# A change to a kernel

A Trainium2 kernel in raw Bass. Each change is traced through the code before it is run; then its result is given, and at the end why.

## The inputs

From the reference program:

~~~python
D_MODEL = 1024
BATCH = 1
SEQ = 512
DEPTH = 2
DEC_BATCH = 1
DEC_SEQ = 2048
PAST_LEN = 128
H_A = 6
HEAD_A = 64
A_W = H_A * HEAD_A
LORA_W = 64
LORA_A = 64
DECAY_SCALE = math.exp(-0.5)
H_B = 6
D_NOPE = 64
D_ROPE = 32
D_QK = D_NOPE + D_ROPE
D_V = 64
B_W = H_B * D_V
Q_RANK = 192
KV_RANK = 128
ROPE_THETA = 10000.0
Q_BLOCK = 128
C_GROUPS = 4
C_W = 256
C_GW = C_W // C_GROUPS
CHUNK = 128
D_MIX = A_W + B_W + C_W
CONV_W = 3
A_CONV_COLS = 3 * A_W + 2 * LORA_W + 2 * LORA_A
IN_COLS = A_CONV_COLS + A_W + Q_RANK + KV_RANK + D_ROPE + B_W + 3 * C_W
NORM_EPS = 1e-6
GN_EPS = 64e-5
kernel_name = "hybrid_rwkv7_mla_gmlp_encoder"
_drawn_inputs = setup_inputs
def setup_inputs(seed: int = 0) -> dict:
    key = jax.random.key(seed)
    ks = jax.random.split(key, 32)
    n = lambda i, shape: jax.random.normal(ks[i], shape, jnp.float32)
    D = D_MODEL
    conv_base = jnp.array([0.25, 1.0, 0.25], jnp.float32)[None, :, None]
    return {
        'x_prompt': n(0, (BATCH, SEQ, D)),
        'x_sample': n(1, (DEC_BATCH, DEC_SEQ, D)),
        'c_prompt': n(2, (BATCH, D)),
        'c_sample': n(3, (DEC_BATCH, D)),
        'norm_w': 1.0 + 0.02 * n(4, (DEPTH, D)),
        'ada_w': n(5, (DEPTH, D, 3 * D)) * (0.5 * D ** -0.5),
        'ada_b': 0.1 * n(6, (DEPTH, 3 * D)),
        'w_in': n(7, (DEPTH, D, IN_COLS)) * D ** -0.5,
        'conv_a': conv_base + 0.1 * n(8, (DEPTH, CONV_W, A_CONV_COLS)),
        'decay_w0': 0.5 * n(9, (DEPTH, 2, A_W)),
        'decay_up': n(10, (DEPTH, 2, LORA_W, A_W)) * (0.5 * LORA_W ** -0.5),
        'iclr_a0': 0.5 * n(11, (DEPTH, 2, A_W)),
        'iclr_up': n(12, (DEPTH, 2, LORA_A, A_W)) * (0.5 * LORA_A ** -0.5),
        'k_k': 0.85 + 0.05 * n(13, (DEPTH, A_W)),
        'k_a': 1.0 + 0.05 * n(14, (DEPTH, A_W)),
        'r_k': 0.1 * n(15, (DEPTH, H_A, HEAD_A)),
        'gn_w': 1.0 + 0.02 * n(16, (DEPTH, A_W)),
        'gn_b': 0.02 * n(17, (DEPTH, A_W)),
        'q_norm_w': 1.0 + 0.02 * n(18, (DEPTH, Q_RANK)),
        'w_uq': n(19, (DEPTH, Q_RANK, H_B * D_QK)) * Q_RANK ** -0.5,
        'kv_norm_w': 1.0 + 0.02 * n(20, (DEPTH, KV_RANK)),
        'w_ukv': n(21, (DEPTH, KV_RANK, H_B * (D_NOPE + D_V))) * KV_RANK ** -0.5,
        'qk_q_norm_w': 1.0 + 0.02 * n(22, (DEPTH, D_QK)),
        'qk_k_norm_w': 1.0 + 0.02 * n(23, (DEPTH, D_QK)),
        'sgu_ln_w': 1.0 + 0.02 * n(24, (DEPTH, C_W)),
        'sgu_ln_b': 0.02 * n(25, (DEPTH, C_W)),
        'w_s': n(26, (DEPTH, C_GROUPS, CHUNK, CHUNK)) * (0.5 * CHUNK ** -0.5),
        'b_s': 1.0 + 0.1 * n(27, (DEPTH, C_GROUPS, CHUNK)),
        'w_out': n(28, (DEPTH, D_MIX, D)) * D_MIX ** -0.5,
    }
def setup_inputs(seed=0):
    import zlib
    import numpy as np
    out = dict(_drawn_inputs(seed))
    spreads = {}
    factors = {'norm_w': 3.784,
     'decay_up': 3.206,
     'k_k': 200.0,
     'k_a': 3.819,
     'gn_w': 187.608,
     'gn_b': 190.743,
     'q_norm_w': 26.461,
     'w_uq': 3.477,
     'kv_norm_w': 29.683,
     'qk_q_norm_w': 29.965,
     'qk_k_norm_w': 27.729,
     'sgu_ln_w': 52.528,
     'sgu_ln_b': 48.112,
     'b_s': 12.842}
    for name, (base, spread) in spreads.items():
        noise = np.random.default_rng([zlib.crc32(name.encode()), seed]).standard_normal(out[name].shape)
        drawn = base * np.exp(spread * noise) if base else spread * noise
        out[name] = __import__('jax').numpy.asarray(drawn.astype(out[name].dtype))
    for name, factor in factors.items():
        out[name] = (out[name] * factor).astype(out[name].dtype)
    return out
~~~

## The kernel

This version passes the check below. Parts that the changes do not touch are left out, as marked.

~~~python
import itertools
import math
from contextlib import ExitStack, contextmanager
import numpy as np
import concourse.bass as bass
from concourse import mybir
F32 = mybir.dt.float32
ALU = mybir.AluOpType
ACT = mybir.ActivationFunctionType
AX = mybir.AxisListType
P = 128
D = 1024
KD = D // P
T0, T1 = 512, 2048
T = T0 + T1
# ... lines 16 to 18 left out
NT = T // P
LAYERS = 2
HA, DH = 6, 64
BA = HA * DH // P
CH = 64
NCONV = 11
NFB = NCONV + BA
WF = NFB * P
DECAY = math.exp(-0.5)
HB, DQK, DN, DR, DV = 6, 96, 64, 32, 64
QR, KVR = 192, 128
CW, CG, CGW = 256, 4, 64
Z_CQ, Z_CKV, Z_KR, Z_GB, Z_U, Z_V, Z_GC, WT = 0, 192, 320, 352, 736, 992, 1248, 1504
SUB = 32
SCW = BA * 4 * CH
# ... lines 34 to 43 stand in the diff
    def add(self, label, engine):
        self.n[engine] += 1
        self.at[label] = len(self.order)
        self.order.append((engine, self.n[engine]))
# ... lines 48 to 58 left out
def stage(nc, names):
    with ExitStack() as ctx:
        sems = [ctx.enter_context(nc.semaphore(f"{n}_{next(STAGES)}")) for n in names.split()]
        with nc.Block() as block:
            yield (block, *sems)
        for s in sems:
            nc.sync.sem_clear(s)
        nc.all_engine_barrier()
class Chain:
    def __init__(self, eng, sem):
        self.eng, self.sem, self.n = eng, sem, 0
# ... lines 70 to 73 left out
    def wait(self, n=None):
        self.eng.wait_ge(self.sem, self.n if n is None else n)
def build(nc, d):
    ctx = ExitStack()
    with ctx:
        def sb(name, shape, c=ctx):
            return c.enter_context(nc.sbuf_tensor(name, shape, F32))
        ps = ctx.enter_context(nc.psum_tensor("ps", [P, 8, 512], F32))
        kc = sb("kc", [P, K_ALL])
# ... lines 83 to 102 left out
def modulation_products(pe, ps, ada, sg, k):
    for b in range(2):
        for c in range(2):
            at = 512 * (2 * b + c)
            last = pe.matmul(ps[64 * c:64 * c + 2, BANK_M + b, :], sg[:, k, :], ada[:, at:at + 512], start=(k == 0), stop=(k == KD - 1))
    return last
def modulation_turned(pe, ps, rows, ident):
    for b in range(2):
        for m in range(4):
            for c in range(2):
                half, at = slice(64 * c, 64 * c + 2), 2 * (4 * b + m)
                last = pe.transpose(ps[:, BANK_M + c, at:at + 2], rows[half, 512 * b + m * P:512 * b + (m + 1) * P], ident[half, 64 * c:64 * c + 2])
    return last
def modulation_columns(v, ps, col, amod, summed):
    made = ps[:, BANK_M:BANK_M + 2, 0:16].rearrange("p c (b m s) -> p b s c m", b=2, s=2)
    column = lambda at: col[:, at:at + KD].rearrange("p (c m) -> p c m", c=2).unsqueeze(1).to_broadcast([P, 2, 2, 4])
    scale, shift = (amod[:, :, n, :].rearrange("p s (c m) -> p s c m", c=2) for n in range(2))
# ... lines 120 to 123 left out
def feature_projection(l, wf, wt, wt_in, cols, sg, nc, d, ps, kc, col, amod, eps, ident):
    NS, NO = 4, 4
    blocks = list(range(NFB))
    uses = Uses()
    order = []
# ... lines 129 to 146 left out
    with ExitStack() as ctx:
        def sb(name, shape):
            return ctx.enter_context(nc.sbuf_tensor(f"feat{l}_" + name, shape, F32))
# ... lines 150 to 161 left out
        with stage(nc, "x_in zeroed square_sums roots normed filled act_out dve_out edges centre tapped conv kept0 kept1 o0 o1 o2 o3 g0 g1 first0 first1 first2 first3 "
# ... lines 163 to 166 left out
            kept, o_sent, g_sent = (kept0, kept1), (o0, o1, o2, o3), (g0, g1)
# ... lines 168 to 402 left out
def token_projection(l, wt, wt_in, nc, d, ps, kc, col, amod, eps, ident):
    NC8 = G // CH
    NB, NH = 3, 3
    HALF = (slice(0, CH), slice(CH, P))
# ... lines 407 to 416 left out
        for pair in range(2):
# ... lines 418 to 437 left out
    with ExitStack() as ctx:
        def sb(name, shape):
            return ctx.enter_context(nc.sbuf_tensor(f"prep{l}_" + name, shape, F32))
# ... lines 441 to 462 left out
        with stage(nc, "up h_in0 h_in1 h_in2 rk_in0 rk_in1 val_in low_in ga_in z_filled z_out piece_sent0 piece_sent1 piece_sent2 "
# ... lines 464 to 760 left out
            def _(v):
# ... lines 762 to 764 left out
                def scaled(kind, a, b):
                    for p in range(2):
                        out_ = sc[:, p::2, :, slot_of(kind, p), :].rearrange("p c m t -> p m c t")
# ... lines 768 to 781 left out
                def direction(g, e):
                    at, before = (1, 0) if e == 0 else (0, 1)
# ... lines 784 to 806 left out
                def solve(g):
                    v.wait_ge(m_in, 16 * 2 * (g + 1))
                    if g:
                        v.wait_ge(x_sent, 16 * 2 * g)
                        v.wait_ge(turned, g)
                    ch.link(v.tensor_scalar(Z[:, :, :], M[:, :, :], -1.0, None, ALU.mult))
                    ch.wait()
                    flat = Z[:, :, :].rearrange("p i c -> p (i c)")
                    for h in range(2):
                        ch.link(v.memset(flat[:, SUB * h:SUB * h + 65 * (SUB - 1) + 1:65], 1.0))
                    Mh = M[:, :, :].rearrange("p i (h c) -> p i h c", h=2)
                    Zh = Z[:, :, :].rearrange("p i (h c) -> p i h c", h=2)
                    for j in range(1, SUB - 1):
                        n = SUB - 1 - j
                        t = prod[:, 0:2 * n * j].rearrange("p (i h c) -> p i h c", i=n, h=2)
                        ch.wait()
                        ch.link(v.tensor_tensor(t, Mh[:, j + 1:SUB, :, j:j + 1].to_broadcast([NP, n, 2, j]),
                                                Zh[:, j:j + 1, :, 0:j].to_broadcast([NP, n, 2, j]), ALU.mult))
                        ch.wait()
                        last = v.tensor_tensor(Zh[:, j + 1:SUB, :, 0:j], Zh[:, j + 1:SUB, :, 0:j], t, ALU.subtract)
                        if j < SUB - 2:
                            ch.link(last)
                        else:
                            last.then_inc(solved, 1)
# ... lines 831 to 834 left out
                for g in range(NG):
# ... lines 836 to 844 left out
                    for m in range(BA):
                        u = ("bonus", g, m)
                        v.wait_ge(filled, uses.ready(u))
                        v.tensor_tensor(val[:, m, :], ps[:, uses.bank(u), :], val[:, m, :], ALU.mult).then_inc(dve_out, 1)
                    decay_sums(g, 0)
                    for m in range(BA):
                        u = ("inv", g, m)
                        v.wait_ge(filled, uses.ready(u))
                        v.tensor_tensor(kk[:, m, :], ps[:, uses.bank(u), :], kk[:, m, :], ALU.mult).then_inc(dve_out, 1)
                    v.wait_ge(dve_out, 2 * BA * (g + 1))
# ... lines 855 to 860 left out
                    if g:
                        solve(g - 1)
                    direction(g, 1)
                solve(NG - 1)
# ... lines 865 to 871 stand in the diff
        return q if e == 0 else NT - 1 - q
# ... lines 873 to 931 stand in the diff
        wuq = sb("wuq", [P, 2, HB * DQK])
        wkv = sb("wkv", [P, HB * (DN + DV)])
        wr = sb("wr", [P, 2, 2, DR])
        tw = sb("tw", [P, 2, 2, HB, DR])
# ... lines 936 to 942 left out
        va = sb("va", [P, HB, DV + 1])
        work = sb("work", [P, NH2 * DQK])
        qT = sb("qT", [DQK, NH2, P])
        sq = work[:, :].rearrange("p (h f) -> p h f", f=DQK)
# ... lines 947 to 955 stand in the diff
            o_sent = (o_sent0, o_sent1)
            emptied = {"act": act_out, "dve": dve_out}
            def wait_for(eng, *label):
                name, n = emptied_by[label]
                eng.wait_ge(emptied[name], n)
            def wait_pe(eng, *label):
                eng.wait_ge(filled, at[label] + 1)
            @block.sync
            def _(sp):
                def load_rows(q):
                    toks = [slice(tile(q, e) * P, (tile(q, e) + 1) * P) for e in range(2)]
                    for e in range(2):
                        for p in range(2):
                            at = (2 * tile(q, e) + p) * SCW
                            sp.dma_start(src[q % 3][:, e, :, 6 * p:6 * p + 4, :].rearrange("p m k t -> p m (k t)"),
                                         d["sc"][e * P:(e + 1) * P, at:at + SCW].rearrange("p (m k) -> p m k", m=BA)).then_inc(rows_in[q % 3], 16)
                    for e in range(2):
                        sp.dma_start(src[q % 3][:, e, :, 4:6, :].rearrange("p m k t -> p m (k t)"), d["zf"][2 * BA * P:3 * BA * P, toks[e].start + 2:toks[e].stop + 2].rearrange("(m p) t -> p m t", p=P)).then_inc(rows_in[q % 3], 16)
                def load_blocks(q):
                    for s in range(2):
                        for p in range(2):
                            e = p ^ s
                            t0 = tile(q, e) * P + CH * p
                            for kind in range(2):
# ... lines 980 to 987 stand in the diff
                    sp.dma_start(rope[:, q % 2, :], d["rope"][rows, :]).then_inc(z_in[q % 2], 16)
                def store_keys(q):
                    wait_for(sp, "QK", q, 1)
                    sp.dma_start(d["qkt"].rearrange("(h f) t -> f h t", f=DQK)[:, :, q * P:(q + 1) * P], qT[:, :, :]).then_inc(qk_sent, 16)
                def store_values(q):
                    wait_for(sp, "QKV", q, 1)
                    sp.dma_start(d["va"][q * P:(q + 1) * P, :], va[:, :, :].rearrange("p h c -> p (h c)")).then_inc(va_sent, 16)
                def store_out(q):
                    wait_for(sp, "O", q)
                    for s in range(2):
# ... lines 998 to 1007 stand in the diff
                    w0 = R_QKW + side * DQK + DN
                    sp.dma_start(wr[:, 0, side, :], d["rows"][l:l + 1, w0:w0 + DR].to_broadcast([P, DR])).then_inc(loaded, 16)
                load_rows(1)
# ... lines 1011 to 1029 stand in the diff
                store_keys(last_q)
                sp.wait_ge(o_sent0, 64 * (NT // 2))
                sp.wait_ge(o_sent1, 64 * (NT // 2))
                sp.wait_ge(va_sent, 16 * NT)
                sp.wait_ge(qk_sent, 16 * NT)
            @block.gpsimd
            def _(p):
                def spread_blocks(q):
# ... lines 1038 to 1063 stand in the diff
                    if q:
                        p.wait_ge(rotated, q)
                    for n in range(2):
                        angle = rope[:, q % 2, n * DR:(n + 1) * DR].unsqueeze(1).unsqueeze(1).to_broadcast([P, 2, HB, DR])
# ... lines 1068 to 1074 left out
                def head_roots(q):
                    p.wait_ge(summed, q + 1)
                    p.tensor_scalar(sn[:, 1, :], sn[:, 0, :], 1e-6, None, ALU.add).then_inc(roots, 1)
                    p.wait_ge(roots, 2 * q + 1)
# ... lines 1079 to 1086 stand in the diff
                p.tensor_scalar(signed[:, :, 0, :], turned[:, :, 1, :], -1.0, None, ALU.mult).then_inc(weighted, 1)
                p.tensor_copy(signed[:, :, 1, :], turned[:, :, 0, :]).then_inc(weighted, 1)
                p.wait_ge(weighted, 2)
                for q in range(NT):
                    weighted_tables(q)
                    if q + 1 < NT:
# ... lines 1093 to 1099 stand in the diff
                def head_squares(q):
                    a.wait_ge(rope_keys, q + 1)
                    wait_for(a, "QKV", q, 1)
                    if q:
                        a.wait_ge(rotated, q)
                    a.activation(sq, qks[q % 2][:, :, :], ACT.Square, scale=DQK ** -0.5).then_inc(squared, 1)
# ... lines 1106 to 1112 left out
                a.wait_ge(zeroed, 3)
                c_squares(0)
                for u in order:
# ... lines 1116 to 1119 left out
                    b1 = ps[:, bank_of[u], :]
                    if name == "T":
                        (m,) = rest
                        if q >= 2:
# ... lines 1124 to 1131 stand in the diff
                        a.activation(kv[q % 2][:, :, :, :].rearrange("p s h i -> p s (h i)"), pair(u, HA * CH), ACT.Copy).then_inc(act_out, 1)
                    elif name == "U0":
                        if q:
# ... lines 1135 to 1148 stand in the diff
                                c_squares(q + 1)
                    elif name == "C":
                        if q:
                            wait_pe(a, "QKV", q - 1, 1)
                        else:
                            a.wait_ge(zeroed, 3)
                        a.activation(cT[:, 0, :], b1[:, 0:P], ACT.Copy, scale=col[:, C_QN:C_QN + 1])
                        a.activation(cT[0:QR - P, 1, :], b1[0:QR - P, P:2 * P], ACT.Copy, scale=col[0:QR - P, C_QN + 1:C_QN + 2])
                        a.activation(cT[:, 2, :], b1[:, 2 * P:3 * P], ACT.Copy, scale=col[:, C_KVN:C_KVN + 1]).then_inc(act_out, 1)
                    elif name == "QKV":
# ... lines 1159 to 1162 left out
                        if n == 0:
                            if q >= 2:
                                wait_pe(a, "QK", q - 2, 1)
                            a.activation(qk[:, 0:HB, :].rearrange("p (n h) f -> p n (h f)", n=2), pair(u, 3 * DQK), ACT.Copy, scale=rq).then_inc(act_out, 1)
                        else:
# ... lines 1168 to 1171 left out
                            a.activation(qk[:, HB:NH2, 0:DN].rearrange("p (n h) f -> p n h f", n=2), b[:, :, :, 0:DN], ACT.Copy, scale=rkv).then_inc(act_out, 1)
                    elif name == "QK":
# ... lines 1174 to 1176 left out
                        a.activation(qT[:, HB * n:HB * (n + 1), :].rearrange("p (k h) t -> p k (h t)", k=2), pair(u, 3 * P)[0:DQK, :, :], ACT.Copy,
                                     scale=col[0:DQK, C_QKW + n:C_QKW + n + 1]).then_inc(act_out, 1)
            @block.vector
            def _(v):
# ... lines 1181 to 1184 left out
                def shared_keys(q):
                    v.wait_ge(z_in[q % 2], 32 * (q // 2 + 1))
                    if q >= 2:
                        wait_pe(v, "QK", q - 2, 1)
                    v.tensor_copy(qks[q % 2][:, HB:NH2, DN:DQK], zb[:, q % 2, Z_KR:Z_KR + DR].unsqueeze(1).to_broadcast([P, HB, DR])).then_inc(rope_keys, 1)
# ... lines 1190 to 1192 left out
                def scale_heads(q):
                    v.wait_ge(roots, 2 * q + 2)
                    qk = qks[q % 2]
                    ch.link(v.tensor_tensor(qk[:, :, :], qk[:, :, :], sn[:, 0, :].unsqueeze(2).to_broadcast([P, NH2, DQK]), ALU.mult))
                def rotate(q):
                    part = qks[q % 2][:, :, DN:DQK]
                    turned = part.rearrange("p h (x f) -> p h x f", x=2)[:, :, ::-1, :]
                    v.wait_ge(tables, q + 1)
                    ch.wait()
                    sides = lambda n: tw[:, n, :, :, :].rearrange("p s h f -> p (s h) f")
                    v.tensor_tensor(rt[:, 0, :, :], part, sides(0), ALU.mult)
                    ch.link(v.tensor_tensor(rt[:, 1, :, :].rearrange("p h (x f) -> p h x f", x=2), turned,
                                            sides(1).rearrange("p h (x f) -> p h x f", x=2), ALU.mult))
                    ch.wait()
                    v.tensor_tensor(part, rt[:, 0, :, :], rt[:, 1, :, :], ALU.add).then_inc(rotated, 1)
                for u in order:
# ... lines 1209 to 1212 left out
                    b = ps[:, bank_of[u], :]
                    if name == "A":
                        (m,) = rest
                        if q >= 2:
# ... lines 1217 to 1233 stand in the diff
                        (s,) = rest
                        n = 2 * q + s
                        old, new = (S[k % 4][:, :, :, :] for k in (n, n + 1))
                        if n:
                            wait_for(v, "S", (n - 1) // 2, (n - 1) % 2)
                        else:
                            v.wait_ge(zeroed, 3)
                        v.wait_ge(pend_m, q + 1)
# ... lines 1242 to 1251 left out
                        scaled.then_inc(dve_out, 1)
                    elif name == "O":
                        if q >= 2:
                            v.wait_ge(o_sent[q % 2], 64 * (q // 2))
                        wait_for(v, "R", q, 1)
                        for s in range(2):
                            last = v.tensor_tensor(out[q % 2][:, s, :].rearrange("p (m o i) -> p o m i", o=2, i=CH),
                                                   ps[:, bank_of[u] + s, 0:HA * CH].rearrange("p (o m i) -> p o m i", o=2, i=CH),
                                                   o1[:, s, :, :].rearrange("p (o m) i -> p o m i", o=2), ALU.add)
                        last.then_inc(dve_out, 1)
                    if u == ("U", last_q, 1):
# ... lines 1263 to 1283 stand in the diff
                    b = ps[:, b0, :]
                    x, t, mt = src[q % 3], tok[q % 2], mats[q % 2]
                    if name == "T":
                        (m,) = rest
# ... lines 1288 to 1294 stand in the diff
                        for kind in (2, 3):
                            for e in range(2):
                                for p in range(2):
                                    first, step_ = (0, kind - 1) if p == 0 else (kind - 1, 4 - kind)
# ... lines 1299 to 1318 stand in the diff
                        for s in range(2):
                            for h, (o, m) in enumerate(heads):
# ... lines 1321 to 1328 stand in the diff
                                for p in range(2):
                                    last = pe.matmul(ps[HALF[p], b0 + s, h * CH:(h + 1) * CH], XT[q % 2][HALF[p], s, h, :], kv[q % 2][HALF[p], s, h, :], start=True, stop=True)
                    elif name == "W1":
                        for e in range(2):
                            for m in range(BA):
                                for o in range(2):
# ... lines 1335 to 1353 stand in the diff
                        for m in range(BA):
                            for e in range(2):
                                p = s ^ e
                                for o in range(2):
                                    last = pe.matmul(ps[HALF[o], b0, (BA * e + m) * CH:(BA * e + m + 1) * CH], t[:, e, m, 2 + p, HALF[o]], t[:, e, m, p, HALF[o]], start=True, stop=True)
                    elif name == "O":
                        wait_for(pe, "U", q, 1)
# ... lines 1361 to 1367 stand in the diff
                        pe.transpose(b[0:QR - P, P:2 * P], zb[:, q % 2, P:QR], ident)
                        last = pe.transpose(b[:, 2 * P:3 * P], zb[:, q % 2, QR:QR + KVR], ident)
                    elif name == "QKV":
                        (n,) = rest
                        wait_for(pe, "C", q)
                        pe.wait_ge(loaded, 64)
# ... lines 1374 to 1381 left out
                    elif name == "QK":
                        (n,) = rest
                        pe.wait_ge(rotated, q + 1)
                        for h in range(HB):
                            last = pe.transpose(ps[0:DQK, b0 + h // 3, (h % 3) * P:(h % 3 + 1) * P], qks[q % 2][:, HB * n + h, :], ident)
                    last.then_inc(filled, 1)
def mla_attention(l, late, late_in, nc, d, ps, kc, col, amod, eps, ident):
# ... lines 1389 to 1393 left out
    NS = len(slots)
    BANK_T, BANK_O, BANK_F = 4, 6, 7
    HALF = (slice(0, DN), slice(DN, P))
# ... lines 1397 to 1408 left out
    due, at = [], 0
# ... lines 1410 to 1426 left out
    with ExitStack() as ctx:
        def sb(name, shape):
            return ctx.enter_context(nc.sbuf_tensor(f"att{l}_" + name, shape, F32))
# ... lines 1430 to 1452 left out
        bank = lambda b: ps[:, b, :].rearrange("p (j c) -> p j c", c=P)
        with stage(nc, "in0 in1 first_in v_in0 v_in1 scored maxed exps turned act_t dve_t summed o_out o_turned normed sent0 sent1 zeroed chain") as (
# ... lines 1455 to 1457 left out
            def _(sp):
                def load_queries(h, c0, c1, sem):
                    w, rows = heads_in[h % 2], d["qkt"][h * DQK:(h + 1) * DQK, c0:c1]
# ... lines 1461 to 1464 left out
                def load_first_keys(h, sem):
                    w, rows = heads_in[h % 2], d["qkt"][(HB + h) * DQK:(HB + h + 1) * DQK, 0:T0]
# ... lines 1467 to 1470 left out
                def load_keys(h, sem):
                    w, rows = heads_in[h % 2], d["qkt"][(HB + h) * DQK:(HB + h + 1) * DQK, T0:T]
# ... lines 1473 to 1677 left out
def out_projection(l, late, late_in, cols, sg, nc, d, ps, kc, col, amod, eps, ident):
    ZW = WT - Z_GB
    U_, V_, GC_ = Z_U - Z_GB, Z_V - Z_GB, Z_GC - Z_GB
# ... lines 1681 to 1683 left out
    order = []
# ... lines 1685 to 1694 left out
    with ExitStack() as ctx:
        def sb(name, shape):
            return ctx.enter_context(nc.sbuf_tensor(f"fin{l}_" + name, shape, F32))
# ... lines 1698 to 1703 left out
        oa = [sb(f"oa{j}", [P, 2, HA * DH]) for j in R4]
# ... lines 1705 to 1710 left out
        more = l + 1 < LAYERS
# ... lines 1712 to 1714 left out
        with stage(nc, "in0 in1 in2 in3 rest0 rest1 rest2 rest3 gate_in gates silu yb_s filled act_out dve_out stats rsv lnd yc_s cent squared vars rsn ya_s added chain sent0 sent1 sent2 sent3 "
# ... lines 1716 to 1722 left out
            def wait_for(eng, label):
                name, n = uses.emptied(label)
                eng.wait_ge(emptied[name], n)
# ... lines 1726 to 1882 left out
            def _(pe):
# ... lines 1884 to 1893 left out
                for u in order:
# ... lines 1895 to 1903 left out
                    elif name == "p":
# ... lines 1905 to 1915 left out
                        if more and c[0] == 0 and n == FIRST + KD:
                            last.then_inc(filled, 1)
# ... lines 1918 to 1920 left out
                    else:
                        turn, first, nb, ready = {"yb": (ob[j], 0, 3, yb_s), "ya": (oa[j][:, 0, :], 0, 3, ya_s), "yc": (z[j], V_, 2, yc_s)}[name]
# ... lines 1923 to 1925 left out
                    last.then_inc(filled, 1)
def shape_constants():
# ... lines 1928 to 1933 left out
    same = j // SUB == i // SUB
    for s in range(2):
        forward = (half ^ s) == 0
        strict, incl, over = (np.where(forward, x, y) for x, y in ((j < i, j > i), (j <= i, j >= i), (j >= i, j <= i)))
        strict_v, incl_v = (np.where(forward, y, x) for x, y in ((j < i, j > i), (j <= i, j >= i)))
        for q, m in enumerate((np.where(half == 0, incl, incl_v), strict, strict_v, np.where(half == 0, incl_v, incl))):
# ... lines 1940 to 1946 stand in the diff
            for n in range(BA):
                k[:, K_HS + m * (32 * (BA - 1) + HA) + 32 * n + h] = 2 * m + np.arange(P) // DH == h
            k[32 * m + h, K_HT:K_HT + P] = 2 * m + np.arange(P) // DH == h
    freqs = np.float32(10000.0) ** (-np.arange(16, dtype=np.float32) / np.float32(16))
# ... lines 1951 to 1954 left out
def kernel(**i):
# ... lines 1956 to 1958 left out
    L = LAYERS
# ... lines 1960 to 1970 left out
    rows = np.concatenate([a["ada_b"], a["qk_q_norm_w"], a["qk_k_norm_w"],
# ... lines 1972 to 1998 left out
~~~

## The check

Each version is built for the chip and then run in the instruction-level simulator with its race detector on. The run must end, and the outputs must be finite and agree with the reference within bounds. A version can fail by a data race, a semaphore race, a deadlock, NaN or inf, wrong values, a read of memory that it has not written, or a refusal by the build. The simulator fills memory that was never written with NaN and refuses most reads of bytes that still belong to an earlier tile. The race detector takes semaphore waits and drains, with what follows from them, as order. Queue order serves between TensorE's matmuls and transposes, except in the row-tile case below; on another engine it does not order a compute instruction's write after an earlier compute instruction's read, whatever the distance. It also counts as data races, when nothing orders them, two engines on one PSUM bank and 32-partition quadrant, reads included; two matmuls from different row tiles of one tiling mode into one bank and quadrant; and two Pool instructions in which different Q7 cores both read or both write the same 16 partitions, the cores being counted from each operand's start partition. A wait on an engine's compute instruction covers its earlier compute instructions. Most reads of SBUF or PSUM bytes last written under another tensor's name are refused, padding included.

## Change 1, to the kernel above

~~~diff
--- before.py
+++ after.py
@@ -34,10 +34,10 @@
 C_NORM, C_CONV, C_W0, C_A0, C_KK, C_KA, C_RK, C_GNW, C_GNB, C_QN, C_KVN, C_BS, C_QKW, C_ADAB, C_ALL = np.cumsum(
     [0, 8, 33, 6, 6, 3, 3, 3, 3, 3, 2, 1, 4, 2, 16]).tolist()
 R_ADAB, R_QKW, R_LNW, R_LNB, R_ALL = np.cumsum([0, 3 * D, 2 * DQK, CW, CW]).tolist()
-K_ID, K_BD, K_MA, K_KX, K_LV, K_RST, K_HS, K_HT, K_ALL = np.cumsum(
-    [0, 128, 128, 512, 4 * CH, CH, 512, BA * (32 * (BA - 1) + HA), P]).tolist()
+K_ID, K_BD, K_MA, K_KX, K_BX, K_RST, K_HS, K_HT, K_ALL = np.cumsum(
+    [0, 128, 128, 512, 4 * CH, SUB, 512, BA * (32 * (BA - 1) + HA), P]).tolist()
 def slot_of(kind, parity):
-    return ((3, 0, 1, 2), (0, 3, 2, 1))[parity % 2][kind]
+    return ((3, 2, 0, 1), (0, 1, 3, 2))[parity % 2][kind]
 class Uses:
     def __init__(self, banks=8, base=0):
         self.order, self.at, self.n, self.banks, self.base = [], {}, {"act": 0, "dve": 0}, banks, base
@@ -865,7 +865,7 @@
 def rwkv_scan(l, nc, d, ps, kc, col, amod, eps, ident):
     NH2 = 2 * HB
     HALF = (slice(0, CH), slice(CH, P))
-    ROWS, BLOCKS = 16 * 6, 16 * 10
+    ROWS, BLOCKS = 16 * 6, 16 * 8
     B_L, B_KV, B_OUT = 1, 2, (0, 3)
     heads = [(o, m) for o in range(2) for m in range(BA)]
     def tile(q, e):
@@ -873,59 +873,67 @@
     def fresh(q, e):
         return q in ((0, T0 // P) if e == 0 else (0, T1 // P))
     def solve(q):
-        return [("Y", q, 0), ("Y", q, 1)], [("XT", q, 0), ("XT", q, 1)]
+        return [("Y", q), ("KV", q), ("XT", q)]
     def applied(q):
         return [("U0", q), ("W1", q)]
+    def off_block(s, p):
+        e = p ^ s
+        return slice(CH * p + SUB * e, CH * p + SUB * (e + 1)), slice(CH * p + SUB * (1 - e), CH * p + SUB * (2 - e)), slice(SUB * (1 - e), SUB * (2 - e))
     def step(q):
         nxt = q + 1
         more = nxt < NT
         T = [[("T", nxt, m)] if more else [] for m in range(BA)]
         A = [[("A", nxt, m)] if more else [] for m in range(BA)]
-        ys, xts = solve(nxt) if more else ([], [])
         turn = [[("QK", q - 1, n)] if q else [] for n in range(2)]
-        out = [("U", q, 0), ("R", q, 0)] + T[0] + T[1] + [("S", q, 0)] + T[2] + [("U", q, 1)] + A[0] + A[1]
-        out += [("R", q, 1)] + turn[0] + ([("S", q, 1)] if more else []) + A[2] + turn[1] + [("O", q)]
+        out = [("U", q, 0), ("R", q, 0)] + T[0] + T[1] + [("S", q, 0)] + T[2] + [("U", q, 1), ("R", q, 1)] + A[0] + A[1] + turn[0]
+        out += ([("S", q, 1)] if more else []) + A[2] + turn[1] + [("O", q)]
         if more:
-            out += [("C", nxt), ("KV", nxt)] + ys + xts + [("QKV", nxt, 0)] + applied(nxt) + [("QKV", nxt, 1)]
+            out += [("C", nxt)] + solve(nxt) + [("QKV", nxt, 0)] + applied(nxt) + [("QKV", nxt, 1)]
         return out
     last_q = NT - 1
-    order = [("C", 0)] + [("T", 0, m) for m in range(BA)] + [("A", 0, m) for m in range(BA)] + [("KV", 0)]
-    order += solve(0)[0] + solve(0)[1] + [("QKV", 0, 0)] + applied(0) + [("QKV", 0, 1)]
+    order = [("C", 0)] + [("T", 0, m) for m in range(BA)] + [("A", 0, m) for m in range(BA)]
+    order += solve(0) + [("QKV", 0, 0)] + applied(0) + [("QKV", 0, 1)]
     for q in range(NT):
         order += step(q)
     order += [("QK", last_q, 0), ("QK", last_q, 1)]
-    by_act = ("T", "Y", "KV", "U0", "W1", "R", "C", "QKV", "QK")
+    by_act = ("T", "Y", "XT", "KV", "U0", "W1", "R", "C", "QKV", "QK")
     singles = ("Y", "XT", "S", "C")
     at, emptied_by, bank_of, bank_before = {}, {}, {}, {}
-    counts, user, used_at = {"act": 0, "dve": 0}, [None] * 8, [-1] * 8
+    counts, user, used_at = {"act": 0, "dve": 0}, [[] for _ in range(8)], [-1] * 8
+    products = [u for u in order if u[0] != "R"]
+    number = {u: n for n, u in enumerate(products)}
     for n, u in enumerate(order):
         eng = "act" if u[0] in by_act else "dve"
         counts[eng] += 1
-        at[u], emptied_by[u] = n, (eng, counts[eng])
+        emptied_by[u] = (eng, counts[eng])
+        if u[0] == "R":
+            at[u], bank_of[u] = at[order[n - 1]], bank_of[order[n - 1]]
+            for b in (bank_of[u], bank_of[u] + 1):
+                user[b] = [order[n - 1], u]
+            continue
+        at[u] = number[u]
         if u[0] in singles:
             banks = [min(range(8), key=lambda b: used_at[b])]
         else:
             b = min(range(0, 8, 2), key=lambda b: max(used_at[b:b + 2]))
             banks = [b, b + 1]
-        bank_of[u], bank_before[u] = banks[0], [user[b] for b in banks if user[b] is not None]
+        bank_of[u], bank_before[u] = banks[0], [f for b in banks for f in user[b]]
         for b in banks:
-            user[b], used_at[b] = u, n
+            user[b], used_at[b] = [u], n
     with ExitStack() as ctx:
         def sb(name, shape):
             return ctx.enter_context(nc.sbuf_tensor(f"scan{l}_" + name, shape, F32))
         src = [sb(f"src{n}", [P, 2, BA, 10, CH]) for n in range(3)]
-        pend = [sb(f"pend{n}", [P, 2, BA, 2]) for n in range(3)]
+        pend = sb("pend", [P, 2 * BA, T // CH])
         pends = [sb(f"pends{n}", [P, 2, 2, BA]) for n in range(2)]
         tok = [sb(f"tok{n}", [P, 2, BA, 4, P]) for n in range(2)]
         mats = [sb(f"mats{n}", [P, HA, 2, 4, CH]) for n in range(2)]
-        X = [sb(f"X{n}", [P, 2, HA, CH]) for n in range(2)]
+        X = [sb(f"X{n}", [P, 2, HA, SUB]) for n in range(2)]
         XT = [sb(f"XT{n}", [P, 2, HA, CH]) for n in range(2)]
-        Y = [sb(f"Y{s}", [P, HA, CH]) for s in range(2)]
-        LT = sb("LT", [P, 2, HA, CH])
+        Y = sb("Y", [P, HA, SUB])
         xc = [sb(f"xc{n}", [P, 2, 2, HA * SUB]) for n in range(2)]
         kv = [sb(f"kv{n}", [P, 2, HA, CH]) for n in range(2)]
         u0 = sb("u0", [P, 2, HA, CH])
-        w1 = sb("w1", [P, 2, 2, BA, CH])
         o1 = sb("o1", [P, 2, HA, CH])
         S = [sb(f"S{n}", [P, 2, BA, CH]) for n in range(4)]
         out = [sb(f"out{n}", [P, 2, HA * DH]) for n in range(2)]
@@ -947,9 +955,9 @@
         rt = work[:, 0:2 * NH2 * DR].rearrange("p (n h f) -> p n h f", n=2, h=NH2)
         def pair(u, n):
             return ps[:, bank_of[u]:bank_of[u] + 2, 0:n]
-        with stage(nc, "zeroed loaded rows_in0 rows_in1 rows_in2 blocks_in0 blocks_in1 z_in0 z_in1 filled act_out dve_out spread masked pend_m "
+        with stage(nc, "zeroed loaded rows_in0 rows_in1 rows_in2 blocks_in0 blocks_in1 z_in0 z_in1 filled act_out dve_out spread ends_in pend_m "
                        "o_sent0 o_sent1 chain va_sent qk_sent c_sums c_roots rope_keys squared tables weighted summed roots rotated") as (
-                block, zeroed, loaded, rows_in0, rows_in1, rows_in2, blocks_in0, blocks_in1, z_in0, z_in1, filled, act_out, dve_out, spread, masked, pend_m,
+                block, zeroed, loaded, rows_in0, rows_in1, rows_in2, blocks_in0, blocks_in1, z_in0, z_in1, filled, act_out, dve_out, spread, ends_in, pend_m,
                 o_sent0, o_sent1, chain, va_sent, qk_sent, c_sums, c_roots, rope_keys, squared, tables, weighted, summed, roots, rotated):
             rows_in, blocks_in = (rows_in0, rows_in1, rows_in2), (blocks_in0, blocks_in1)
             z_in = (z_in0, z_in1)
@@ -980,8 +988,6 @@
                                 rows = ((kind * 2 + e) * NG + t0 // G) * BA * (G // SUB)
                                 blocks = d["xi"][rows:rows + BA * (G // SUB), :].rearrange("(q n) (i c) -> (n i) q c", q=BA, i=SUB)
                                 sp.dma_start(xc[q % 2][HALF[p], kind, s, :].rearrange("p (q c) -> p q c", q=BA), blocks[t0 % G:t0 % G + CH, :, :]).then_inc(blocks_in[q % 2], 16)
-                    for e in range(2):
-                        sp.dma_start(pend[q % 3][:, e, :, :], d["pe"][e * BA * P:(e + 1) * BA * P, tile(q, e) * 2:tile(q, e) * 2 + 2].rearrange("(m p) t -> p m t", p=P)).then_inc(blocks_in[q % 2], 16)
                 def load_z(q):
                     rows = slice(q * P, (q + 1) * P)
                     sp.dma_start(zb[:, q % 2, :], d["zt"][rows, 0:Z_GB]).then_inc(z_in[q % 2], 16)
@@ -998,10 +1004,11 @@
                         for p in range(2):
                             e = p ^ s
                             row = e * T + tile(q, e) * P + CH * p
-                            sp.dma_start(d["oa"][row:row + CH, :], out[q % 2][HALF[p], s, :]).then_inc(o_sent[q % 2], 16)
+                            sp.dma_start(d["oa"][row:row + CH, :], out[q % 2][HALF[1 - p], s, :]).then_inc(o_sent[q % 2], 16)
                 load_z(0)
                 load_rows(0)
                 load_blocks(0)
+                sp.dma_start(pend[:, :, :], d["pe"].rearrange("(m p) t -> p m t", p=P)).then_inc(ends_in, 16)
                 sp.dma_start(wuq[:, :, :], d["w_uq"][:, l * 2:(l + 1) * 2, :]).then_inc(loaded, 16)
                 sp.dma_start(wkv[:, :], d["w_ukv"][l * P:(l + 1) * P, :]).then_inc(loaded, 16)
                 for side in range(2):
@@ -1011,19 +1018,18 @@
                 load_blocks(1)
                 load_z(1)
                 for q in range(NT):
+                    if q and q + 1 < NT:
+                        sp.wait_ge(rotated, q)
+                        load_z(q + 1)
                     if q + 2 < NT:
                         if q:
-                            wait_pe(sp, "R", q - 1, 1)
-                            sp.wait_ge(pend_m, q)
+                            wait_pe(sp, "U", q - 1, 1)
                         else:
                             wait_pe(sp, "A", 0, BA - 1)
-                        sp.wait_ge(spread, 4 * q + 4)
+                        sp.wait_ge(spread, 3 * q + 3)
                         load_rows(q + 2)
                         load_blocks(q + 2)
                     store_values(q)
-                    if q and q + 1 < NT:
-                        sp.wait_ge(rotated, q)
-                        load_z(q + 1)
                     if q:
                         store_keys(q - 1)
                     store_out(q)
@@ -1038,26 +1044,19 @@
                     p.wait_ge(blocks_in[q % 2], BLOCKS * (q // 2 + 1))
                     if q >= 2:
                         wait_pe(p, "W1", q - 2)
-                    for kind, tensor in ((1, XT), (0, X)):
-                        for s in range(2):
-                            at_mask = K_KX + (2 * kind + s) * CH
-                            mask = kc[:, at_mask:at_mask + CH].rearrange("p (n c) -> p n c", c=SUB).unsqueeze(1).to_broadcast([P, HA, CH // SUB, SUB])
-                            block_ = xc[q % 2][:, kind, s, :].rearrange("p (h c) -> p h c", c=SUB).unsqueeze(2).to_broadcast([P, HA, CH // SUB, SUB])
-                            p.tensor_tensor(tensor[q % 2][:, s, :, :].rearrange("p h (n c) -> p h n c", c=SUB), block_, mask, ALU.mult).then_inc(spread, 1)
-                def between_blocks(q):
-                    for m in range(BA):
-                        wait_for(p, "A", q, m)
-                        if q and m == 0:
-                            wait_pe(p, "Y", q - 1, 1)
-                        p.tensor_tensor(LT[:, :, m:HA:BA, :].rearrange("p s o i -> p o s i"), mats[q % 2][:, m:HA:BA, :, B_L, :],
-                                        kc[:, K_LV:K_LV + CH].unsqueeze(1).unsqueeze(1).to_broadcast([P, 2, 2, CH]), ALU.mult).then_inc(masked, 1)
+                    p.tensor_tensor(X[q % 2][:, :, :, :].rearrange("p s h c -> p (s h) c"), xc[q % 2][:, 0, :, :].rearrange("p s (h c) -> p (s h) c", c=SUB),
+                                    kc[:, K_BX:K_BX + SUB].unsqueeze(1).to_broadcast([P, 2 * HA, SUB]), ALU.mult).then_inc(spread, 1)
+                    for s in range(2):
+                        at_mask = K_KX + (2 + s) * CH
+                        mask = kc[:, at_mask:at_mask + CH].rearrange("p (n c) -> p n c", c=SUB).unsqueeze(1).to_broadcast([P, HA, CH // SUB, SUB])
+                        block_ = xc[q % 2][:, 1, s, :].rearrange("p (h c) -> p h c", c=SUB).unsqueeze(2).to_broadcast([P, HA, CH // SUB, SUB])
+                        p.tensor_tensor(XT[q % 2][:, s, :, :].rearrange("p h (n c) -> p h n c", c=SUB), block_, mask, ALU.mult).then_inc(spread, 1)
                 def order_pend(q):
-                    p.wait_ge(blocks_in[q % 2], BLOCKS * (q // 2 + 1))
                     if q >= 2:
                         wait_for(p, "S", q - 2, 1)
                     for s in range(2):
                         for e in range(2):
-                            last = p.tensor_copy(pends[q % 2][:, s, e, :], pend[q % 3][:, e, :, s ^ e])
+                            last = p.tensor_copy(pends[q % 2][:, s, e, :], pend[:, BA * e:BA * (e + 1), 2 * tile(q, e) + (s ^ e)])
                     last.then_inc(pend_m, 1)
                 def weighted_tables(q):
                     p.wait_ge(z_in[q % 2], 32 * (q // 2 + 1))
@@ -1079,8 +1078,8 @@
                     p.tensor_tensor(sn[:, 0, :], sn[:, 1, :], eps[:, 0:1].to_broadcast([P, NH2]), ALU.pow).then_inc(roots, 1)
                 latent_roots(0)
                 spread_blocks(0)
+                p.wait_ge(ends_in, 16)
                 order_pend(0)
-                between_blocks(0)
                 p.wait_ge(loaded, 64)
                 turned = wr[:, 0, :, :].rearrange("p s (x f) -> p s x f", x=2)
                 signed = wr[:, 1, :, :].rearrange("p s (x f) -> p s x f", x=2)
@@ -1093,7 +1092,6 @@
                         order_pend(q + 1)
                         spread_blocks(q + 1)
                         latent_roots(q + 1)
-                        between_blocks(q + 1)
                     head_roots(q)
             @block.scalar
             def _(a):
@@ -1124,8 +1122,13 @@
                             wait_pe(a, "O", q - 2)
                         a.activation(tok[q % 2][:, :, m, :, :].rearrange("p e k t -> p e (k t)"), pair(u, 512), ACT.Copy).then_inc(act_out, 1)
                     elif name == "Y":
-                        (s,) = rest
-                        a.activation(Y[s][:, :, :].rearrange("p h i -> p (h i)"), b1[:, 0:HA * CH], ACT.Copy).then_inc(act_out, 1)
+                        a.activation(Y[:, :, :].rearrange("p h i -> p (h i)"), b1[:, 0:HA * SUB], ACT.Copy).then_inc(act_out, 1)
+                    elif name == "XT":
+                        for s in range(2):
+                            for p in range(2):
+                                into, _, cols_ = off_block(s, p)
+                                last = a.activation(XT[q % 2][into, s, :, cols_], b1[into, 0:HA * SUB].rearrange("p (h c) -> p h c", c=SUB), ACT.Copy, scale=-1.0)
+                        last.then_inc(act_out, 1)
                     elif name == "KV":
                         if q >= 2:
                             wait_pe(a, "U0", q - 2)
@@ -1135,14 +1138,15 @@
                             wait_for(a, "U", q - 1, 1)
                         a.activation(u0[:, :, :, :].rearrange("p s h i -> p s (h i)"), pair(u, HA * CH), ACT.Copy, scale=-1.0).then_inc(act_out, 1)
                     elif name == "W1":
-                        if q:
-                            wait_pe(a, "U", q - 1, 1)
-                        a.activation(w1[:, :, :, :, :].rearrange("p c e m i -> p c (e m i)"), pair(u, HA * CH), ACT.Copy, scale=-1.0).then_inc(act_out, 1)
+                        a.activation(src[q % 3][:, :, :, 1:9:7, :].rearrange("p e m c i -> p c (e m) i"), pair(u, HA * CH).rearrange("p c (n i) -> p c n i", i=CH), ACT.Copy, scale=-1.0).then_inc(act_out, 1)
                     elif name == "R":
                         (s,) = rest
                         if q:
                             wait_for(a, "O", q - 1)
-                        a.activation(o1[:, s, :, :].rearrange("p (o m) i -> p o (m i)", o=2), pair(u, BA * CH), ACT.Copy).then_inc(act_out, 1)
+                        for p in range(2):
+                            c0 = BA * CH * (p ^ s)
+                            last = a.activation(o1[HALF[1 - p], s, :, :].rearrange("p (o m) i -> p o (m i)", o=2), ps[HALF[1 - p], bank_of[u]:bank_of[u] + 2, c0:c0 + BA * CH], ACT.Copy)
+                        last.then_inc(act_out, 1)
                         if s == 1:
                             head_squares(q)
                             if q + 1 < NT:
@@ -1217,17 +1221,13 @@
                             wait_pe(v, "O", q - 2)
                         v.tensor_tensor(mats[q % 2][:, m:HA:BA, :, :, :].rearrange("p o s k i -> p o (s k i)"), pair(u, 512),
                                         kc[:, K_MA:K_MA + 512].unsqueeze(1).to_broadcast([P, 2, 512]), ALU.mult).then_inc(dve_out, 1)
-                    elif name == "XT":
-                        (s,) = rest
-                        v.wait_ge(spread, 4 * (q + 1))
-                        x = XT[q % 2][:, s, :, :].rearrange("p h i -> p (h i)")
-                        v.tensor_tensor(x, x, b[:, 0:HA * CH], ALU.subtract).then_inc(dve_out, 1)
                     elif name == "U":
                         (s,) = rest
                         wait_for(v, "U0", q)
                         for p in range(2):
                             out_ = tok[q % 2][HALF[p], p ^ s, :, p, :].rearrange("p m (o i) -> p o m i", o=2)
-                            last = v.tensor_tensor(out_, pair(u, BA * CH)[HALF[p], :, :].rearrange("p o (m i) -> p o m i", m=BA),
+                            c0 = BA * CH * (p ^ s)
+                            last = v.tensor_tensor(out_, ps[HALF[p], bank_of[u]:bank_of[u] + 2, c0:c0 + BA * CH].rearrange("p o (m i) -> p o m i", m=BA),
                                                    u0[HALF[p], s, :, :].rearrange("p (o m) i -> p o m i", o=2), ALU.add)
                         last.then_inc(dve_out, 1)
                     elif name == "S":
@@ -1263,21 +1263,20 @@
                         head_sums(last_q)
                     if name == "A" and q and rest == [2]:
                         head_sums(q - 1)
-                    if name == "O" and q < last_q:
-                        shared_keys(q + 1)
+                    if name == "O":
+                        if q < last_q:
+                            shared_keys(q + 1)
                         scale_heads(q)
-                    if name == "XT" and rest == [1] and q:
-                        rotate(q - 1)
-                    if u == ("O", last_q):
-                        scale_heads(last_q)
-                        rotate(last_q)
-                    if u == ("XT", 0, 1):
+                        rotate(q)
+                    if u == ("A", 0, BA - 1):
                         shared_keys(0)
             @block.tensor
             def _(pe):
                 pe.wait_ge(zeroed, 3)
                 for u in order:
                     name, q, *rest = u
+                    if name == "R":
+                        continue
                     for f in bank_before[u]:
                         wait_for(pe, *f)
                     b0 = bank_of[u]
@@ -1288,7 +1287,7 @@
                         if m == 0:
                             pe.wait_ge(rows_in[q % 3], ROWS * (q // 3 + 1))
                         for e in range(2):
-                            for n, at_ in enumerate((3, 5, 1, 7)):
+                            for n, at_ in enumerate((3, 5, 0, 8)):
                                 last = pe.transpose(ps[:, b0 + e, n * P:(n + 1) * P], x[:, e, m, at_:at_ + 2, :].rearrange("p k t -> p (k t)"), ident)
                     elif name == "A":
                         (m,) = rest
@@ -1299,20 +1298,22 @@
                                     first += 4 * (p ^ e)
                                     for o in range(2):
                                         blocks = ps[HALF[p ^ (kind - 2)], b0 + o, :].rearrange("p (b i) -> p b i", i=CH)[:, first:first + step_ + 1:step_, :]
-                                        last = pe.matmul(blocks, x[HALF[o], e, m, 6 * p + slot_of(kind, p), :], x[HALF[o], e, m, 6 * p:6 * p + 4:3, :], start=True, stop=True)
+                                        last = pe.matmul(blocks, x[HALF[o], e, m, 6 * p + slot_of(kind, p), :], x[HALF[o], e, m, 2 + 4 * p:4 + 4 * p, :], start=True, stop=True)
                     elif name == "Y":
-                        (s,) = rest
-                        pe.wait_ge(masked, BA * (q + 1))
-                        pe.wait_ge(spread, 4 * (q + 1))
+                        wait_for(pe, "A", q, BA - 1)
+                        pe.wait_ge(spread, 3 * (q + 1))
                         for h in range(HA):
-                            for p in range(2):
-                                last = pe.matmul(b[HALF[p], h * CH:(h + 1) * CH], LT[HALF[p], s, h, :], X[q % 2][HALF[p], s, h, :], start=True, stop=True)
+                            for s in range(2):
+                                for p in range(2):
+                                    rows, into, cols_ = off_block(s, p)
+                                    last = pe.matmul(b[into, h * SUB:(h + 1) * SUB], mt[rows, h, s, B_L, cols_], X[q % 2][rows, s, h, :], start=True, stop=True)
                     elif name == "XT":
-                        (s,) = rest
-                        wait_for(pe, "Y", q, s)
+                        wait_for(pe, "Y", q)
                         for h in range(HA):
-                            for p in range(2):
-                                last = pe.matmul(b[HALF[p], h * CH:(h + 1) * CH], Y[s][HALF[p], h, :], XT[q % 2][HALF[p], s, h, :], start=True, stop=True)
+                            for s in range(2):
+                                for p in range(2):
+                                    into, rows, cols_ = off_block(s, p)
+                                    last = pe.matmul(b[into, h * SUB:(h + 1) * SUB], Y[rows, h, :], XT[q % 2][rows, s, h, cols_], start=True, stop=True)
                     elif name == "KV":
                         wait_for(pe, "A", q, BA - 1)
                         wait_for(pe, "T", q, BA - 1)
@@ -1321,8 +1322,7 @@
                                 for p in range(2):
                                     last = pe.matmul(ps[HALF[p], b0 + s, h * CH:(h + 1) * CH], mt[HALF[1 - p], h, s, B_KV, :], t[HALF[1 - p], p ^ s, m, p, HALF[o]], start=True, stop=True)
                     elif name == "U0":
-                        for s in range(2):
-                            wait_for(pe, "XT", q, s)
+                        wait_for(pe, "XT", q)
                         wait_for(pe, "KV", q)
                         for s in range(2):
                             for h in range(HA):
@@ -1335,19 +1335,19 @@
                                     for p in range(2):
                                         c0 = CH * (BA * e + m)
                                         last = pe.matmul(ps[HALF[o], b0 + p, c0:c0 + CH], t[HALF[p], e, m, p, HALF[o]], XT[q % 2][HALF[p], p ^ e, BA * o + m, :], start=True, stop=True)
-                    elif name in ("U", "R"):
+                    elif name == "U":
                         (s,) = rest
                         n = 2 * q + s
                         if n:
                             wait_for(pe, "S", (n - 1) // 2, (n - 1) % 2)
-                        if name == "U":
-                            wait_for(pe, "W1", q)
+                        wait_for(pe, "W1", q)
                         for m in range(BA):
                             for e in range(2):
-                                p = s ^ e
+                                at_ = 1 if s ^ e == 0 else 7
+                                c0 = CH * (BA * e + m)
                                 for o in range(2):
-                                    w = w1[HALF[o], p, e, m, :] if name == "U" else x[HALF[o], e, m, 6 * p + slot_of(1, p), :]
-                                    last = pe.matmul(ps[HALF[p], b0 + o, m * CH:(m + 1) * CH], w, S[n % 4][HALF[o], e, m, :], start=True, stop=True)
+                                    w = x[HALF[o], e, m, at_:at_ + 2, :].rearrange("p k i -> p (k i)")
+                                    last = pe.matmul(ps[:, b0 + o, c0:c0 + CH], w, S[n % 4][HALF[o], e, m, :], start=True, stop=True)
                     elif name == "S":
                         (s,) = rest
                         wait_for(pe, "U", q, s)
@@ -1361,7 +1361,7 @@
                         for s in range(2):
                             for h, (o, m) in enumerate(heads):
                                 for p in range(2):
-                                    last = pe.matmul(ps[HALF[p], b0 + s, h * CH:(h + 1) * CH], mt[:, h, s, B_OUT[p], :], t[:, p ^ s, m, p, HALF[o]], start=True, stop=True)
+                                    last = pe.matmul(ps[HALF[1 - p], b0 + s, h * CH:(h + 1) * CH], mt[:, h, s, B_OUT[p], :], t[:, p ^ s, m, p, HALF[o]], start=True, stop=True)
                     elif name == "C":
                         pe.wait_ge(z_in[q % 2], 32 * (q // 2 + 1))
                         pe.transpose(b[:, 0:P], zb[:, q % 2, 0:P], ident)
@@ -1940,7 +1940,8 @@
             k[:, K_MA + 256 * s + q * CH:K_MA + 256 * s + (q + 1) * CH] = m
         k[:, K_KX + CH * s:K_KX + CH * (s + 1)] = over & same
         k[:, K_KX + CH * (2 + s):K_KX + CH * (3 + s)] = incl & same
-    k[:, K_LV:K_LV + CH] = ~same
+    c, r = np.arange(SUB)[None, :], j % SUB
+    k[:, K_BX:K_BX + SUB] = np.where(j < SUB, r >= c, r <= c)
     k[:, K_RST:K_RST + G] = np.arange(G) % CH != 0
     for m in range(BA):
         for h in range(HA):
~~~

### Trace

1. The hunks, in order.
- Constants: `K_LV` (64 columns) becomes `K_BX` (32), and `slot_of` permutes the `src` slots.
- `BLOCKS` goes from 160 to 128, and `solve` becomes Y, KV, XT. `off_block` gives 32-row blocks. `step` puts `("R", q, s)` right after `("U", q, s)`.
- Bank planner: R takes `at` and `bank_of` from the preceding U, and `user[b]` becomes a list.
- Buffers: `pend` is whole, X and Y shrink, and LT and w1 go.
- Semaphores: `masked` becomes `ends_in`.
- SP: one `pend` load, `out` halves swapped on store, `load_z` earlier, spread counted by 3.
- Pool: one X product and two XT products; `between_blocks` goes.
- ACT: Y, XT, W1 (into `src` slots 1 and 8), and R from the U banks.
- DVE: U reads columns by `p ^ s`; XT leaves; `rotate(q)` moves to O.
- PE: R is skipped, T and A use new slots, Y and XT use 32-row blocks, U has 128 output rows, and O has swapped halves.
- The host mask `K_BX`.

2. Slots. For parity 0, kinds 0..3 sit at 3, 2, 0, 1; for parity 1 they sit at 6, 7, 9, 8. The T transposes take pairs (3,4), (5,6), (0,1), (8,9). Before, the last two were (1,2) and (7,8), holding kinds 2,3 and 3,2; the new pairs hold the same kinds in the same order. A's moving operand `2 + 4 * p:4 + 4 * p` is slots 2,3 = kinds 1,0 and slots 6,7 = kinds 0,1, which equals the old order of `6 * p:6 * p + 4:3`. Consistent.

3. W1 into `src`. `1:9:7` is slots 1 and 8, both kind 3. Their readers are T and A on PE, and the W1 matmuls follow both in PE order. ACT's evacuation comes after the W1 product is filled, so the overwrite is ordered. The (e m) merge has one step, 10*CH. U's stationary operand for `s ^ e == 0` is slots 1,2, giving U in partitions 0-63 and R in 64-127. For the other case it is slots 7,8, giving R in 0-63 and U in 64-127. The DVE reads `HALF[p]` at e = p^s and ACT reads `HALF[1 - p]` at the same columns. O lands in `HALF[1 - p]` and is stored from there. The values are right.

4. Blocks. With (s,p) = (0,0), Y has rows 0-31 into 32-63. With (0,1) it is rows 96-127 into 64-95; (1,0) is 32-63 into 0-31; (1,1) is 64-95 into 96-127. Could two row tiles meet in one bank and quadrant? No: each output quadrant has one row tile, and XT reverses the same map. U writes bank b0+o from row half o, so that is also clean. The X mask keeps r>=c for j<32, the forward half, where `off_block` reads rows with e = 0. It agrees with the old `over`.

5. DMA counts. Blocks: 2*2*2 = 8 DMAs = 128 = `16 * 8`. Spread is 3 per q; SP waits 3q+3 and PE waits 3(q+1). `load_rows(q + 2)` overwrites `src[(q-1)%3]` after `wait_pe(sp, "U", q - 1, 1)`, and U is the last PE reader. ACT's W1 write there precedes U through `wait_for(pe, "W1", q)`. `pend` is loaded once, and Pool waits `ends_in` at 16 before `order_pend(0)`.

6. Can the moved `rotate` deadlock? Take q=1. SP's `load_z(2)` needs rotated 1, which is rotate(0) after O(0). That needs roots 2, from head_roots(0), which needs head_sums(0) after A(1,2); A(1,2) stands before O(0). It also needs latent_roots(1), whose c_squares(1) runs at R(0,1) on z loaded in the prologue. For a middle q, `load_z(q + 1)` is issued once rotated reaches q, before the stores, so c_squares(q+1) at R(q,1) gets its data. At the last q, head_sums follows U(last,1), and R(last,1) on ACT needs no later DVE work. No cycle. The `work` reuse is ordered too: sums, then roots through Pool, then scale, rotate and the `rotated` wait in head_squares.

7. PSUM sharing of U and R. The planner sets `at[u], bank_of[u] = at[order[n - 1]], bank_of[order[n - 1]]`, so both evacuations become ready on the same filled count and have the same two banks. The first use is q=0, s=0.
- DVE for U(0,0): `wait_for(v, "U0", q)`, then p=0 reads partitions 0-63, columns 0-191, of b0 and b0+1, and p=1 reads partitions 64-127, columns 192-383.
- ACT for R(0,0): no wait at q=0 in the branch. Then p=0 reads partitions 64-127, columns 0-191, of both banks, and p=1 reads partitions 0-63, columns 192-383.

The bytes are disjoint, but banks b0 and b0+1 are read in all four quadrants by both engines. Does column disjointness help? The Trainium skill's PSUM page says a different address in the same bank and quadrant still collides, ScalarE read against VectorE read included.

8. Does a wait order them? The lines that open the ACT and DVE loops are left out and untouched. They served the old code, where R had its own banks, and the printed R branch gains no `wait_for(a, "U", q, s)`. The U branch waits for U0 only, an ACT item before this R. ACT's preceding items for q=0 (QKV 0, U0, W1, QKV 1) wait for nothing later on DVE. PE's `bank_before`, now listing both U and R, protects only the next matmul into those banks. For q=10, `wait_for(a, "O", q - 1)` orders R after O(9), which is earlier than U(10,0). At the last q, U(39)/R(39) are the same (NT is 2560/128 = 20, so the last q is 19, and the pair is U(19)/R(19)). Nothing orders either pair.

9. Correction to step 8's numbers: with NT = 20 the middle trip q=10 stands and the last is q=19. The pair repeats at every q and both s, 40 times in a layer.

10. Remaining places. Y is one buffer: ACT rewrites it for q+1 after the Y product of q+1, which follows PE's XT(q) reads in queue order. `u0` and `o1` keep their waits. SBUF use falls in X, Y, LT and w1, while `pend` grows little. No other fault appears.

11. Weighing. Values, counts and waits elsewhere hold. The fault is the ACT/DVE pair on the shared U/R banks, unordered on every schedule from the first U onward and counted by the detector even for reads. The forecast is a data race through a PSUM bank conflict.

Verdict before the run: it fails with a data race (chance of passing: 6 in 100).

### Result

The version failed with a data race.

~~~text
PsumBankConflict: PSUM bank conflict (core 0): DVE READ(ps) and the earlier Activation READ(ps) both use PSUM bank 2, partitions 0-31, and nothing orders them: the earlier instruction is Activation instruction #480 and engine DVE is only synchronized with Activation instructions through #476.
Prior Instruction I-6772 : ACT Activation out=[dt.float32@scan0_o1_set:[[768, 64], [1, 384]]] in=[dt.float32@ps_set+1216:[[4096, 64], [512, 2], [1, 192]], 0, 1, 0] func=ActivationFunctionType.Copy  update:S[act_out_98]++1
Current Instruction I-7914 : DVE TensorTensor wait:S[act_out_98]>=9 out=[dt.float32@scan0_tok0_set:[[3072, 64], [64, 2], [512, 3], [1, 64]]] in=[dt.float32@ps_set+1024:[[4096, 64], [512, 2], [1, 192]], dt.float32@scan0_u0_set:[[768, 64], [1, 384]]] op=AluOpType.add 
~~~

## Trying a fix

Steps 7 and 8 found this. `act_out` at 9 is U0's evacuation, so the DVE read at ps+1024 is U(0,0), p = 0. Activation #480 at ps+1216, column 192 of bank 2, is R(0,0), p = 1. R must wait for U.

~~~diff
--- before.py
+++ after.py
@@ -1144,4 +1144,5 @@
                         if q:
                             wait_for(a, "O", q - 1)
+                        wait_for(a, "U", q, s)
                         for p in range(2):
                             c0 = BA * CH * (p ^ s)
~~~

The unconditional wait puts both R reads after both U reads, at every q and s; `bank_before` already holds the next matmul behind both. The risk is a cycle, but U on DVE needs only U0, its product and earlier DVE work, none of which waits for the same R. No count or buffer changes. A hidden fault in the moved `rotate`, the block solve or the `src` writes remains possible, yet their printed waits hold. Chance of passing: 86 in 100.

The patched version passed the check.

The run confirms that the missing order between the U and R reads was the fault that stopped the check; the patched version was not run on a chip. The patch cures it: both DVE reads of a U finish before ACT's R reads start. The change stays whole, and the possible overlap of the two evacuations is given up. The printed code shows no second place that needs this wait.

## Why change 1 failed

The deciding rule, in the check's text and on the Trainium skill's PSUM page, is bank and quadrant, reads included, so disjoint columns do not help. Before the change R had its own product and its own banks, and `bank_before` held each later matmul behind the reader of its banks.

A chip would be harmed when the two reads overlap: the skill page measured ScalarE-read with VectorE-read on one bank and quadrant raising PSUM_COLLISION (status 1004), with mostly wrong data. This kernel on a chip: not run.

The trace in hindsight. The forecast before the first run was right, and by the real cause. Steps 7 and 8 decided it: step 7 has the partitions and columns that the message prints, and step 8 finds no wait between the pair.

Step 8 is false where it says "At the last q, U(39)/R(39)": NT is 2560/128 = 20, so the last q is 19, as step 9 puts right. The 40 pairs a layer (20 times 2) recount correctly.

Step 8 leaned on left-out loop openings; the message settles that they give no order. Step 6 leaned in part on left-out bodies (`c_squares`, `head_sums`). The pass of the patched version, which adds one wait, settles the doubts of steps 2 to 6 and 10 for the simulator: slots, blocks, counts, the moved `rotate`.

To carry over. When a change lets two engines access one PSUM bank and quadrant, two reads included, look for an order between the accesses. Disjoint columns do not separate them. Different banks or quadrants do, and so does an order made by waits, whether direct or through other instructions.
